# A change to a kernel

A Trainium2 kernel in Tile. Each change is traced through the code before it is run; then its result is given, and at the end why.

## The inputs

From the reference program:

~~~python
D_MODEL = 1024
BATCH = 1
SEQ = 128
DEPTH = 2
DEC_BATCH = 1
DEC_SEQ = 256
PAST_LEN = 128
GRID_W = 64
DN_HEADS = D_MODEL // 128
DN_DK = 128
DN_DV = 128
DN_CHUNK = 64
CONV_K = 3
SC_WIDTH = D_MODEL
ATT_HEADS = D_MODEL // 128
ATT_KV_HEADS = ATT_HEADS // 4
HEAD_DIM = 128
Q_BLOCK = 128
ROPE_THETA = 10000.0
MLP_HIDDEN = 4 * D_MODEL
N_BRANCH = 3
RMS_EPS = 1e-6
IN_SIZES = (DN_HEADS * DN_DK, DN_HEADS * DN_DK, DN_HEADS * DN_DV, DN_HEADS * DN_DV, 2 * DN_HEADS, 2 * DN_HEADS, SC_WIDTH, SC_WIDTH, SC_WIDTH, ATT_HEADS * HEAD_DIM, ATT_KV_HEADS * HEAD_DIM, ATT_KV_HEADS * HEAD_DIM, N_BRANCH * D_MODEL)
IN_TOTAL = sum(IN_SIZES)
kernel_name = "hybrid_flow_prefix_trunk_step"
~~~

The reference program's inputs, by name, type and shape:

~~~text
x_prompt: float32 [1, 128, 1024]
x_sample: float32 [1, 256, 1024]
cache_k: float32 [1, 2, 128, 2, 128]
cache_v: float32 [1, 2, 128, 2, 128]
state_dn: float32 [1, 2, 2, 8, 128, 128]
c: float32 [1, 1024]
c_ctx: float32 [1024]
w_mod: float32 [2, 1024, 6144]
b_mod: float32 [2, 6144]
g_pre_mix: float32 [2, 1024]
g_post_mix: float32 [2, 1024]
g_pre_mlp: float32 [2, 1024]
g_post_mlp: float32 [2, 1024]
w_in: float32 [2, 1024, 11808]
w_conv_dn: float32 [2, 3, 3072]
a_log: float32 [2, 2, 8]
dt_bias: float32 [2, 2, 8]
g_dn_out: float32 [2, 128]
w_conv_sc: float32 [2, 3, 1024]
g_q: float32 [2, 128]
g_k: float32 [2, 128]
w_br_dn: float32 [2, 1024, 1024]
w_br_sc: float32 [2, 1024, 1024]
w_br_att: float32 [2, 1024, 1024]
w_out: float32 [2, 1024, 1024]
w_mlp_up: float32 [2, 1024, 4096]
w_mlp_down: float32 [2, 4096, 1024]
~~~

## The kernel

This version passes the check below. Parts that the changes do not touch are left out, as marked.

~~~python
from contextlib import ExitStack
import numpy as np
import concourse.bass as bass
import concourse.tile as tile
from concourse import mybir
F32 = mybir.dt.float32
F32R = mybir.dt.float32r
AF = mybir.ActivationFunctionType
ALU = mybir.AluOpType
AX = mybir.AxisListType
ADD, SUB, MUL = ALU.add, ALU.subtract, ALU.mult
P = 128
L = 2
H = 8
T = 384
EPS = 1e-6
STREAMS = ((0, 128), (128, 384))
CW = 1088
# ... lines 19 to 24 stand in the diff
    top = ExitStack()
    const = top.enter_context(tc.tile_pool(name="const", bufs=1))
    wp = top.enter_context(tc.tile_pool(name="wp", bufs=3))
    hp = top.enter_context(tc.tile_pool(name="hp", bufs=1))
    tr = top.enter_context(tc.tile_pool(name="tr", bufs=6))
    sm = top.enter_context(tc.tile_pool(name="sm", bufs=1))
    dram = top.enter_context(tc.tile_pool(name="dram", bufs=2, space=bass.MemoryType.DRAM))
    pmm = top.enter_context(tc.tile_pool(name="pmm", bufs=4, space=bass.MemoryType.PSUM))
    pax = top.enter_context(tc.tile_pool(name="pax", bufs=4, space=bass.MemoryType.PSUM))
    def trt(name="tr"):
        return tr.tile([P, T], F32, tag="tr", name=name)
    def mmtile():
        return pmm.tile([P, 512], F32, tag="mm", name="mm")
    def axtile():
        return pax.tile([P, 512], F32, tag="ax", name="ax")
    ident = const.tile([P, P], F32, name="ident")
    ones = const.tile([P, P], F32, name="ones")
    utri = const.tile([P, P], F32, name="utri")
    ltri = const.tile([P, P], F32, name="ltri")
    sel = const.tile([P, 3, 3], F32, name="sel")
    delta = const.tile([P, 2, 3, 32], F32, name="delta")
    rc = const.tile([P, 2, P], F32, name="rc")
    rs = const.tile([P, 2, P], F32, name="rs")
    mhalf = const.tile([P, 48], F32, name="mhalf")
    xe = const.tile([P, 2, 3, P], F32, name="xe")
    csil = const.tile([P, 8, 32], F32, name="csil")
    bmod = const.tile([P, L, 6, 8], F32, name="bmod")
    gn = const.tile([P, L, 4, 8], F32, name="gn")
    mod = const.tile([P, L, 6, 2, 8], F32, name="mod")
    gpre = const.tile([P, L, 2, 2, 8], F32, name="gpre")
    gpost = const.tile([P, L, 2, 2, 8], F32, name="gpost")
    cdn = const.tile([P, L, 24, 3], F32, name="cdn")
    csc = const.tile([P, L, 8, 3], F32, name="csc")
    gdn = const.tile([P, L], F32, name="gdn")
    gqc = const.tile([P, L], F32, name="gqc")
    alog = const.tile([P, L, 16], F32, name="alog")
    dtb = const.tile([P, L, 16], F32, name="dtb")
    gqb = const.tile([P, L, P], F32, name="gqb")
    gkb = const.tile([P, L, P], F32, name="gkb")
    h_hi = [hp.tile([P, T], F32R, tag=f"hh{k}", name=f"hh{k}") for k in range(8)]
    h_lo = [hp.tile([P, T], F32R, tag=f"hl{k}", name=f"hl{k}") for k in range(8)]
    xt = [hp.tile([P, T], F32, tag=f"xt{k}", name=f"xt{k}") for k in range(8)]
    ot = [hp.tile([P, T], F32, tag=f"ot{k}", name=f"ot{k}") for k in range(8)]
    a_hi = [hp.tile([P, T], F32R, tag=f"ah{k}", name=f"ah{k}") for k in range(8)]
    a_lo = [hp.tile([P, T], F32R, tag=f"al{k}", name=f"al{k}") for k in range(8)]
    aacts = list(zip(a_hi, a_lo))
    S = {}
    fetched = {}
    def fetch(key):
        kind = key[0]
        if kind == "w":
            src, n = aps["wf"][key[1], key[2]], 1024
        elif kind == "q":
            src, n = aps["wq"][key[1], key[2], key[3]], 1024
        elif kind == "g":
            src, n = aps["wdg"][key[1], key[2], key[3]], 1024
# ... lines 81 to 89 left out
        hi = wp.tile([P, CW], F32R, tag="wh", name="wh")
        lo = wp.tile([P, CW], F32R, tag="wl", name="wl")
        ACT.copy(hi[:, :n], raw[:, :n])
        DVE.tensor_tensor(out=lo[:, :n], in0=raw[:, :n], in1=hi[:, :n].bitcast(F32), op=SUB)
        fetched[key] = (hi, lo)
    def rsqrt(src, n, tag):
        y = sm.tile([P, n], F32, tag=tag + "y", name=tag + "y", bufs=2)
        t = sm.tile([P, n], F32, tag=tag + "t", name=tag + "t", bufs=2)
        POOL.tensor_tensor(out=y, in0=src, in1=mhalf[:, :n], op=ALU.pow)
        DVE.tensor_tensor(out=t, in0=y, in1=y, op=MUL)
        DVE.tensor_tensor(out=t, in0=t, in1=src, op=MUL)
        DVE.tensor_scalar(out=t, in0=t, scalar1=-0.5, scalar2=1.5, op0=MUL, op1=ADD)
        DVE.tensor_tensor(out=y, in0=y, in1=t, op=MUL)
        return y
# ... lines 104 to 109 left out
    def bcast_rsqrt(ps):
        ms = sm.tile([P, 3], F32, tag="n_ms", name="n_ms", bufs=2)
        DVE.tensor_scalar(out=ms, in0=ps[:, 0:3], scalar1=EPS, scalar2=None, op0=ADD)
# ... lines 113 to 115 left out
        for t in (1, 2):
            DVE.tensor_scalar(out=dg[:, t * P:(t + 1) * P], in0=ident, scalar1=y[:, t:t + 1], scalar2=None, op0=MUL)
        rb = axtile()
        for t in range(3):
            PE.matmul(rb[:, t * P:(t + 1) * P], lhsT=ones, rhs=dg[:, t * P:(t + 1) * P], start=True, stop=True)
        return rb
    def split(k, src):
        ACT.copy(a_hi[k], src)
        POOL.tensor_tensor(out=a_lo[k], in0=src, in1=a_hi[k].bitcast(F32), op=SUB)
    def fm_mm(ps, w, acts, first=True, last=True):
        hi, lo = w
        for k, (ah, al) in enumerate(acts):
            wh, wl = hi[:, k * P:(k + 1) * P], lo[:, k * P:(k + 1) * P]
            PE.matmul(ps[:, :T], lhsT=wh, rhs=ah, start=first and k == 0, stop=False)
            PE.matmul(ps[:, :T], lhsT=wh, rhs=al, start=False, stop=False)
# ... lines 131 to 138 stand in the diff
        def run(ch):
            ps = mmtile()
            fm_mm(ps, ch[0], acts)
            evac(ps)
        G([("w", l, row)], run)
    def TM(kind, l, g, n, evac):
        st = {}
        def half(kh):
            def run(ch):
                hi, lo = ch[0]
                if kh == 0:
                    st["ps"] = [mmtile() for _ in range(3)]
                for t in range(3):
                    ps = st["ps"][t]
                    for k in range(4):
                        kk = kh * 4 + k
                        ah = h_hi[kk][:, t * P:(t + 1) * P]
                        al = h_lo[kk][:, t * P:(t + 1) * P]
                        wh, wl = hi[:, k * n:(k + 1) * n], lo[:, k * n:(k + 1) * n]
                        PE.matmul(ps[:, :n], lhsT=ah, rhs=wh, start=kk == 0, stop=False)
                        PE.matmul(ps[:, :n], lhsT=ah, rhs=wl, start=False, stop=False)
                        PE.matmul(ps[:, :n], lhsT=al, rhs=wh, start=False, stop=kk == 7)
                    if kh == 1:
                        evac(t, ps)
            return run
        G([(kind, l, g, 0)], half(0))
        G([(kind, l, g, 1)], half(1))
    def setup():
        SP.dma_start(csil[:, :, 0:2], aps["cond"])
        for t_, n_ in ((sel, "sel"), (ident, "ident"), (bmod, "bmod"), (gn, "gn")):
            SP.dma_start(t_, aps[n_])
        POOL.memset(csil[:, :, 2:32], 0.0)
        POOL.memset(mhalf, -0.5)
        POOL.memset(ones, 1.0)
        POOL.memset(xe, 0.0)
        th = const.tile([P, 8, 2], F32, name="cth")
        cr = const.tile([P, 8, 2], F32, name="craw")
        DVE.tensor_copy(cr, csil[:, :, 0:2])
        ACT.activation(out=th, in_=cr, func=AF.Tanh, scale=0.5)
        DVE.scalar_tensor_tensor(out=th, in0=th, scalar=1.0, in1=cr, op0=ADD, op1=MUL)
        DVE.tensor_scalar(out=csil[:, :, 0:2], in0=th, scalar1=0.5, scalar2=None, op0=MUL)
    def late_consts():
        for t_, n_ in ((utri, "utri"), (ltri, "ltri"), (delta, "delta"), (rc, "rc"), (rs, "rs"), (cdn, "cdn"),
                       (csc, "csc"), (gdn, "gdn"), (gqc, "gqc")):
            SP.dma_start(t_, aps[n_])
        for t_, n_ in ((alog, "alog"), (dtb, "dtb"), (gqb, "gqb"), (gkb, "gkb")):
            SP.dma_start(t_, aps[n_].partition_broadcast(P))
    def modpiece(l, piece):
        st = {}
        def run_k(k):
            def run(ch):
                raw = ch[0]
                if k == 0:
                    st["ps"] = axtile()
                for j in range(4):
                    PE.matmul(st["ps"][32 * j:32 * j + 32, :256], lhsT=csil[:, k, :],
                              rhs=raw[:, j * 256:(j + 1) * 256], start=k == 0, stop=k == 7,
                              tile_position=(0, 32 * j))
                if k == 7:
                    done()
            return run
        def done():
# ... lines 201 to 237 left out
        ps = axtile() if want_stats else None
# ... lines 239 to 244 left out
    def layer(l):
        st = {}
# ... lines 247 to 252 left out
        def pre_h():
            if l == 0:
                S["xdram"] = aps["x"]
            else:
                xd = S["xdram"] = dram.tile([P, 8, T], F32, name="xd")
                for k in range(8):
                    SP.dma_start(xd[:, k, :], xt[k])
            make_h(l, 0, S["pre"])
        def open_mixer():
            es = st["es"] = ExitStack()
            mk = lambda n, b=1: es.enter_context(tc.tile_pool(name=n + str(l), bufs=b))
            st["kq"] = mk("kq", 2)
            at = st["at"] = mk("at")
            st["dn"] = mk("dn")
            st["KTp"] = at.tile([P, 2, P], F32, name="KTp")
            st["KTs"] = at.tile([P, 2, T], F32, name="KTs")
            st["V"] = at.tile([P, 4, 2, P], F32, name="V")
            st["cq"] = at.tile([P, 2, P], F32, name="cq")
            st["sq"] = at.tile([P, 2, P], F32, name="sq")
            SP.dma_start(st["KTs"][:, :, 0:P], aps["ckT"][l])
            SP.dma_start(st["V"][:, 3], aps["cv"][l])
            gq = gqb[:, l:l + 1, :].to_broadcast([P, 2, P])
            POOL.tensor_tensor(out=st["cq"], in0=rc, in1=gq, op=MUL)
            POOL.tensor_tensor(out=st["sq"], in0=rs, in1=gq, op=MUL)
            st["bt"] = sm.tile([P, 2, 8, 3], F32, tag="bt", name="bt")
            st["z"] = sm.tile([P, 2, 8, 3], F32, tag="z", name="z")
        def rope(dst, t1, u):
            d, a, b = (v.rearrange("p n (x h m) -> p n x h m", x=2, h=2) for v in (dst, t1, u))
            for hf in range(2):
                for n in range(dst.shape[1]):
                    DVE.tensor_tensor(out=d[:, n, :, hf], in0=a[:, n, :, hf], in1=b[:, n, :, 1 - hf], op=ADD)
        def evac_k(t, ps):
            at = st["at"]
            ss = at.tile([P, 2], F32, tag="kss", name="kss", bufs=2)
            for kv in range(2):
                junk = trt("junk")
                ACT.activation(out=junk[:, :P], in_=ps[:, kv * P:(kv + 1) * P], func=AF.Square,
                               accum_out=ss[:, kv:kv + 1])
            DVE.tensor_scalar(out=ss, in0=ss, scalar1=1.0 / P, scalar2=EPS, op0=MUL, op1=ADD)
            r = rsqrt(ss, 2, "k_")
            kn = trt("kn")
            knv = kn[:, :256].rearrange("p (n d) -> p n d", n=2)
            for kv in range(2):
                DVE.scalar_tensor_tensor(out=knv[:, kv], in0=ps[:, kv * P:(kv + 1) * P], scalar=r[:, kv:kv + 1],
                                         in1=gkb[:, l, :], op0=MUL, op1=MUL)
            ACT.activation(out=st["bt"][:, :, :, t], in_=ps[:, 256:272].rearrange("p (d h) -> p d h", d=2),
                           func=AF.Tanh, scale=0.5)
            if t == 0:
                SP.dma_start(aps["nk"][l], knv)
                src = knv
            else:
                t1 = trt("kt1")
                u = trt("ku")
                t1v, uv = (v[:, :256].rearrange("p (n d) -> p n d", n=2) for v in (t1, u))
                POOL.tensor_tensor(out=t1v, in0=knv, in1=rc[:, t - 1:t, :].to_broadcast([P, 2, P]), op=MUL)
                DVE.tensor_tensor(out=uv, in0=knv, in1=rs[:, t - 1:t, :].to_broadcast([P, 2, P]), op=MUL)
                rope(knv, t1v, uv)
                src = knv
            ps2 = axtile()
            for kv in range(2):
                PE.transpose(ps2[:, kv * P:(kv + 1) * P], src[:, kv, :], ident)
# ... lines 314 to 324 left out
        def gates():
            C = lambda n: sm.tile([P, 48], F32, tag=n, name=n)
            z = st["z"].rearrange("p d h t -> p (d h t)")
            bt = st["bt"].rearrange("p d h t -> p (d h t)")
# ... lines 329 to 352 left out
            gc, dl, gl = C("gc"), C("dl"), C("gl")
# ... lines 354 to 360 left out
            ps2 = axtile()
# ... lines 362 to 364 left out
            scr = dram.tile([48, P], F32, name="scr")
# ... lines 366 to 374 left out
        def evac_qkv(h, which):
            def run(ps):
                kq = st["kq"]
                c = trt("c")
                conv(ps[:, :T], cdn[:, l, 8 * which + h, :], c, 0)
                th = trt("th")
                ACT.activation(out=th, in_=c, func=AF.Tanh, scale=0.5)
                if which < 2:
                    d = kq.tile([P, T], F32, tag="QT" if which == 0 else "KT", name="QK")
                else:
                    d = trt("vt")
                DVE.scalar_tensor_tensor(out=d, in0=th, scalar=1.0, in1=c, op0=ADD, op1=MUL)
                pt = axtile()
                for t in range(3):
                    PE.transpose(pt[:, t * P:(t + 1) * P], d[:, t * P:(t + 1) * P], ident)
                if which < 2:
                    ss = kq.tile([P, 3], F32, tag="ssq" if which == 0 else "ssk", name="ss")
                    for t in range(3):
                        junk = trt("junk")
                        ACT.activation(out=junk[:, :P], in_=pt[:, t * P:(t + 1) * P], func=AF.Square,
                                       accum_out=ss[:, t:t + 1])
                    st[("QT", "KT")[which], h] = d
                    st[("ssq", "ssk")[which], h] = ss
                if which > 0:
                    tok = kq.tile([P, 3, P], F32, tag="Kt" if which == 1 else "Vt", name="tok")
                    ACT.copy(tok.rearrange("p t d -> p (t d)"), pt[:, :T])
                    st[("", "Kt", "Vt")[which], h] = tok
            return run
        def evac_dg(g):
            def run(t, ps):
                kq = st["kq"]
                if t == 0:
                    st["sg", g] = kq.tile([P, 3, 256], F32, tag="sg", name="sg", bufs=1)
                th = trt("gth")
                ACT.activation(out=th[:, :256], in_=ps[:, :256], func=AF.Tanh, scale=0.5)
# ... lines 410 to 448 stand in the diff
                PE.matmul(pg[:, s], lhsT=KT[:, s], rhs=KT[:, s], start=True, stop=True)
# ... lines 450 to 504 stand in the diff
                    for j, (d, t) in enumerate(probs):
                        PE.matmul(pz[:, j * P:(j + 1) * P], lhsT=NT[:, d, t, :], rhs=src[:, d, t, :],
                                  start=True, stop=True)
# ... lines 508 to 513 stand in the diff
                    PE.matmul(pk[:, j * P:(j + 1) * P], lhsT=KT[:, t * P:(t + 1) * P], rhs=Sx[:, d, :],
                              start=True, stop=True)
                for j, (d, t) in enumerate(probs):
                    DVE.scalar_tensor_tensor(out=R[:, d, t, :], in0=pk[:, j * P:(j + 1) * P],
                                             scalar=cS[:, d, t:t + 1], in1=R[:, d, t, :], op0=MUL, op1=ADD)
# ... lines 519 to 525 stand in the diff
            pS = axtile()
            for j, (d, t) in enumerate(first + prompt):
                PE.matmul(pS[:, j * P:(j + 1) * P], lhsT=Kt[:, t, :], rhs=vd[:, j, :], start=True, stop=True)
            S1 = W("S1", [2, P])
            for j, (d, t) in enumerate(first):
                DVE.scalar_tensor_tensor(out=S1[:, d, :], in0=S0[:, d, :], scalar=egl[:, d, t:t + 1],
                                         in1=pS[:, j * P:(j + 1) * P], op0=MUL, op1=ADD)
# ... lines 533 to 540 stand in the diff
                for d in range(2):
                    PE.matmul(s, lhsT=E[:, d, t, :], rhs=Y[:, d, t, :], start=d == 0, stop=t == 0 and d == 1)
                if t:
# ... lines 544 to 566 stand in the diff
                at = st["at"]
                if t == 0:
                    st["qss", g] = at.tile([P, 3, 2], F32, tag="qss", name="qss", bufs=2)
                    st["qT", g] = at.tile([P, 2, T], F32, tag="qT", name="qT", bufs=1)
                ss = st["qss", g]
                for hh in range(2):
                    junk = trt("junk")
                    ACT.activation(out=junk[:, :P], in_=ps[:, hh * P:(hh + 1) * P], func=AF.Square,
                                   accum_out=ss[:, t, hh:hh + 1])
                q = trt("q")
                qv = q[:, :256].rearrange("p (n d) -> p n d", n=2)
                pv = ps[:, :256].rearrange("p (n d) -> p n d", n=2)
                if t == 0:
                    ACT.copy(qv, pv)
                else:
                    u = trt("qu")
                    uv = u[:, :256].rearrange("p (n d) -> p n d", n=2)
                    DVE.tensor_tensor(out=qv, in0=pv, in1=st["cq"][:, t - 1:t, :].to_broadcast([P, 2, P]), op=MUL)
                    DVE.tensor_tensor(out=uv, in0=pv, in1=st["sq"][:, t - 1:t, :].to_broadcast([P, 2, P]), op=MUL)
                    rope(qv, qv, uv)
                ps2 = axtile()
                for hh in range(2):
                    PE.transpose(ps2[:, hh * P:(hh + 1) * P], qv[:, hh, :], ident)
                ACT.copy(st["qT", g][:, :, t * P:(t + 1) * P], ps2[:, :256].rearrange("p (n d) -> p n d", n=2))
            return run
        def attn_scale(g):
            at = st["at"]
            ss = st["qss", g].rearrange("p t n -> p (t n)")
            ms = at.tile([P, 6], F32, tag="qms", name="qms", bufs=2)
            DVE.tensor_scalar(out=ms, in0=ss, scalar1=1.0 / P, scalar2=EPS, op0=MUL, op1=ADD)
            r = rsqrt(ms, 6, "q_")
# ... lines 598 to 609 stand in the diff
                n = P if t == 0 else T
                ps = axtile()
                PE.matmul(ps[:, :n], lhsT=qT[:, hh, t * P:(t + 1) * P],
                          rhs=st["KTp"][:, kv, :] if t == 0 else st["KTs"][:, kv, :], start=True, stop=True)
                m1, s1 = mx[:, t:t + 1], smx[:, t:t + 1]
                DVE.tensor_reduce(out=m1, in_=ps[:, :n], axis=AX.X, op=ALU.max)
                DVE.tensor_scalar(out=m1, in0=m1, scalar1=sc[:, t, hh:hh + 1], scalar2=-1.0, op0=MUL, op1=MUL)
# ... lines 617 to 637 stand in the diff
                if which == 0:
                    c = st["scx"] = kq.tile([P, T], F32, tag="scx", name="scx", bufs=1)
                    ACT.copy(c, ps[:, :T])
                elif which == 1:
                    p = trt("scp")
                    DVE.tensor_tensor(out=p, in0=ps[:, :T], in1=st["scx"], op=MUL)
                    c = st["scc"] = kq.tile([P, T], F32, tag="scc", name="scc", bufs=1)
                    conv(p, csc[:, l, f, :], c, 0)
                else:
                    y = trt("scy")
# ... lines 648 to 657 stand in the diff
            def run(ps):
                th, mix = st["gth", f], xt[f]
                if first:
                    DVE.scalar_tensor_tensor(out=mix, in0=th, scalar=1.0, in1=ps[:, :T], op0=ADD, op1=MUL)
                else:
                    DVE.scalar_tensor_tensor(out=th, in0=th, scalar=1.0, in1=ps[:, :T], op0=ADD, op1=MUL)
                    POOL.tensor_tensor(out=mix, in0=mix, in1=th, op=ADD)
            return run
        def split_mix(f):
            DVE.tensor_scalar(out=xt[f], in0=xt[f], scalar1=0.5, scalar2=None, op0=MUL)
            split(f, xt[f])
        if l == 0:
            X(setup)
            X(pre0)
            items.extend(modpiece(0, 1) + modpiece(0, 0))
            X(late_consts)
        X(pre_h)
        X(open_mixer)
        TM("k", l, 0, 272, evac_k)
        TM("k", l, 1, 272, evac_v)
        X(gates)
        def qkv(h):
# ... lines 680 to 719 stand in the diff
        m2 = list(spread)
        def more(n):
            for _ in range(min(n, len(m2))):
                items.append(m2.pop(0))
        for f in range(8):
            merge(f, W_BRDN, 0, False)
            more(2)
        for f in range(8):
            X(split_mix, f)
        def reload_x():
            for k in range(8):
                SP.dma_start(xt[k], S["xdram"][:, k, :])
        X(reload_x)
# ... lines 733 to 748 left out
        def evac_up(k):
            def run(ps):
                r, u = trt("relu"), trt("u2")
                ACT.activation(out=r, in_=ps[:, :T], func=AF.Relu)
                DVE.tensor_tensor(out=u, in0=ps[:, :T], in1=r, op=MUL)
                hi, lo = st["u"][k]
                ACT.copy(hi, u)
                POOL.tensor_tensor(out=lo, in0=u, in1=hi.bitcast(F32), op=SUB)
            return run
        def down(m, hf):
            w = W_DOWN + 4 * m + 2 * hf
            box = {}
            def run(j):
                def go(ch):
                    if j == 0:
                        box["ps"] = mmtile()
                    ps = box["ps"]
                    fm_mm(ps, ch[0], st["u"][8 * j:8 * j + 8], j == 0, j == 1)
                    if j == 1:
                        if hf == 0:
                            ACT.copy(ot[m], ps[:, :T])
                        else:
                            DVE.tensor_tensor(out=ot[m], in0=ps[:, :T], in1=ot[m], op=ADD)
                            post_evac(l, 1, m, ot[m])
                return go
# ... lines 774 to 781 left out
        def end():
# ... lines 783 to 785 left out
            else:
                residual(False)
                for k in range(8):
                    SP.dma_start(aps["y"][:, k, :], xt[k])
        X(end)
    for l in range(L):
        layer(l)
    order = [key for keys, _ in items for key in keys]
    nxt = used = 0
    ahead = 2
    for keys, fn in items:
        used += len(keys)
        while nxt < min(len(order), used + ahead):
# ... lines 799 to 804 stand in the diff
    c = {"ident": np.eye(P, dtype=np.float32)}
    c["utri"] = (i[:, None] <= i[None, :]).astype(np.float32)
    c["ltri"] = (i[:, None] >= i[None, :]).astype(np.float32)
    sel = np.zeros((P, 3, 3), np.float32)
# ... lines 809 to 811 left out
    delta = np.zeros((P, 2, 3, 32), np.float32)
    for p in range(P):
        delta[p, 0, :, p % 32] = 1.0
        delta[p, 1, :, 31 - p % 32] = 1.0
    c["delta"] = delta
# ... lines 817 to 829 left out
def layout(d):
# ... lines 831 to 851 left out
    dq, dk, dv, dg, db, da, sb, scg, sx, aq, ak, av, mg = np.split(
# ... lines 853 to 857 left out
    dn = a["w_mlp_down"].reshape(L, 4, 8, P, 8, P).transpose(0, 4, 1, 3, 2, 5).reshape(L, 32, P, 1024)
# ... lines 859 to 865 left out
def kernel(**inputs):
# ... lines 867 to 870 left out
    aps = {k[3:]: nc.dram_tensor(k, v.shape, mybir.dt.from_np(v.dtype), kind="ExternalInput").ap()
           for k, v in arrays.items()}
    for k, s in OUTS.items():
        aps[k] = nc.dram_tensor(f"out_{k}", s, F32, kind="ExternalOutput").ap()
# ... lines 875 to 881 left out
~~~

## The check

Each version is built for the chip and then run in the instruction-level simulator with its race detector on. The run must end, and the outputs must be finite and agree with the reference within bounds. A version can fail by a data race, a semaphore race, a deadlock, NaN or inf, wrong values, a read of memory that it has not written, or a refusal by the build. The simulator fills memory that was never written with NaN and refuses most reads of bytes that still belong to an earlier tile. Tile gives a tile its slot at its first write; tiles of one tag take their slots in the order in which the code first writes them, while other ready work may be reordered; a deadlock over slots is found when the kernel is built.

## Change 1, to the kernel above

~~~diff
--- before.py
+++ after.py
@@ -19,6 +19,8 @@
 W_DK, W_DQ, W_DV, W_SB, W_SCG, W_SX, W_MG = 0, 8, 16, 24, 32, 40, 48
 W_BRDN, W_BRSC, W_BRATT, W_OUT, W_UP, W_DOWN = 72, 80, 88, 96, 104, 136
 NW = 168
+RATE_A = 4
+RATE_B = 2
 def build(tc, aps):
     nc = tc.nc
     PE, ACT, DVE, POOL, SP = nc.tensor, nc.scalar, nc.vector, nc.gpsimd, nc.sync
@@ -131,8 +133,28 @@
             PE.matmul(ps[:, :T], lhsT=wl, rhs=ah, start=False, stop=last and k == 7)
     hacts = list(zip(h_hi, h_lo))
     items = []
+    threads = []
+    done = set()
     def X(fn, *a):
         items.append(((), lambda _: fn(*a)))
+    def advance(th, n):
+        for _ in range(n):
+            try:
+                next(th[0])
+            except StopIteration:
+                threads.remove(th)
+                done.add(th[2])
+                return False
+        return True
+    def START(name, rate, gen, *a):
+        items.append(((), lambda _: threads.append([gen(*a), rate, name])))
+    def JOIN(*names):
+        def run(_):
+            for name in names:
+                while name not in done:
+                    for th in list(threads):
+                        advance(th, 1)
+        items.append(((), run))
     def G(keys, fn):
         items.append((tuple(keys), fn))
     def FM(l, row, acts, evac):
@@ -410,39 +432,35 @@
                 DVE.scalar_tensor_tensor(out=st["sg", g][:, t, :], in0=th[:, :256], scalar=1.0, in1=ps[:, :256],
                                          op0=ADD, op1=MUL)
             return run
-        def delta_head(h):
-            dn, kq = st["dn"], st["kq"]
-            KT, QT, Kt, Vt = st["KT", h], st["QT", h], st["Kt", h], st["Vt", h]
-            ssk, ssq = st["ssk", h], st["ssq", h]
-            sel3 = lambda v: v.rearrange("p (d h t) -> p d h t", d=2, h=8)[:, :, h, :]
-            gc, egc, edl, egl = (sel3(st[n]) for n in ("gc", "egc", "edl", "egl"))
-            bt = st["bt"][:, :, h, :]
+        sel3 = lambda v, h: v.rearrange("p (d h t) -> p d h t", d=2, h=8)[:, :, h, :]
+        def rows(h):
+            return st["scr"].rearrange("(d h t) f -> d h t f", d=2, h=8)[:, h]
+        def delta_a(h):
+            while ("KT", h) not in st or ("Vt", h) not in st:
+                yield
+            dn = st["dn"]
             W = lambda n, s, b=1: dn.tile([P] + s, F32, tag=n, name=n, bufs=b)
-            S0 = W("S0", [2, P])
-            SP.dma_start(S0, aps["st"][l, h])
+            KT, QT, ssk = st["KT", h], st["QT", h], st["ssk", h]
+            gc, egc, bt = sel3(st["gc"], h), sel3(st["egc"], h), st["bt"][:, :, h, :]
             E = W("E", [2, 3, P], 2)
-            SP.dma_start(E.rearrange("p d t f -> p d (t f)"),
-                         st["scr"].rearrange("(d h t) f -> d h (t f)", d=2, h=8)[:, h, :].partition_broadcast(P))
-            Qe = W("Qe", [2, 2, P])
-            ACT.activation(out=Qe, in_=E[:, :, 1:3, :], func=AF.Exp)
-            for d in range(2):
-                POOL.tensor_tensor(out=Qe[:, d], in0=Qe[:, d], in1=QT[:, P:T].rearrange("p (t f) -> p t f", t=2),
-                                   op=MUL)
+            SP.dma_start(E.rearrange("p d t f -> p d (t f)"), rows(h).rearrange("d t f -> d (t f)").partition_broadcast(P))
+            kk = W("kk", [3], 2)
+            DVE.tensor_scalar(out=kk, in0=ssk, scalar1=4 * EPS, scalar2=None, op0=ADD)
+            rk = rsqrt(kk, 3, "rk_")
+            rk2 = W("rk2", [3], 2)
+            DVE.reciprocal(out=rk2, in_=kk)
+            cM, cS, cV = W("cM", [2, 3], 2), W("cS", [2, 3], 2), W("cV", [2, 3], 2)
+            bc = lambda v: v.unsqueeze(1).to_broadcast([P, 2, 3])
+            DVE.scalar_tensor_tensor(out=cM, in0=bt, scalar=-0.5, in1=bc(rk2), op0=MUL, op1=MUL)
+            DVE.scalar_tensor_tensor(out=cV, in0=bt, scalar=0.25, in1=bc(rk), op0=MUL, op1=MUL)
+            DVE.tensor_tensor(out=cS, in0=cM, in1=egc, op=MUL)
+            yield
             for d in range(2):
                 DVE.tensor_tensor(out=E[:, d], in0=E[:, d], in1=gc[:, d, :].unsqueeze(2).to_broadcast([P, 3, P]),
                                   op=SUB)
             ACT.activation(out=E, in_=E, func=AF.Abs)
             ACT.activation(out=E, in_=E, func=AF.Exp, scale=-1.0)
-            kk = W("kk", [3])
-            DVE.tensor_scalar(out=kk, in0=ssk, scalar1=4 * EPS, scalar2=None, op0=ADD)
-            rk = rsqrt(kk, 3, "rk_")
-            rk2 = W("rk2", [3])
-            DVE.reciprocal(out=rk2, in_=kk)
-            cM, cS, cV = W("cM", [2, 3]), W("cS", [2, 3]), W("cV", [2, 3])
-            bc = lambda v: v.unsqueeze(1).to_broadcast([P, 2, 3])
-            DVE.scalar_tensor_tensor(out=cM, in0=bt, scalar=-0.5, in1=bc(rk2), op0=MUL, op1=MUL)
-            DVE.scalar_tensor_tensor(out=cV, in0=bt, scalar=0.25, in1=bc(rk), op0=MUL, op1=MUL)
-            DVE.tensor_tensor(out=cS, in0=cM, in1=egc, op=MUL)
+            yield
             pg, pq = axtile(), axtile()
             for t in range(3):
                 s = slice(t * P, (t + 1) * P)
@@ -450,55 +468,82 @@
             for t in range(3):
                 s = slice(t * P, (t + 1) * P)
                 PE.matmul(pq[:, s], lhsT=KT[:, s], rhs=QT[:, s], start=True, stop=True)
+            while h and ("nt", h - 1) not in done:
+                yield
             M = W("M", [2, 3, P])
             for d in range(2):
                 for t in range(3):
                     DVE.scalar_tensor_tensor(out=M[:, d, t, :], in0=pg[:, t * P:(t + 1) * P],
                                              scalar=cM[:, d, t:t + 1], in1=E[:, d, t, :], op0=MUL, op1=MUL)
+                yield
             for d in range(2):
                 DVE.tensor_tensor(out=E[:, d].rearrange("p t f -> p (t f)"), in0=pq[:, :T],
                                   in1=E[:, d].rearrange("p t f -> p (t f)"), op=MUL)
-                sg = 1 if d == 0 else -1
-                POOL.affine_select(out=E[:, d], in_=E[:, d], compare_op=ALU.is_ge, fill=0.0, base=0,
-                                   pattern=[[0, 3], [sg, P]], channel_multiplier=-sg)
-            Mc, Xc, Pr, MB = (W(n, [2, 3, 32]) for n in ("Mc", "Xc", "Pr", "MB"))
+            yield
+            Mc, Pr, MB = (W(n, [2, 3, 32]) for n in ("Mc", "Pr", "MB"))
+            Xc = W("Xc", [2, 3, 32], 2)
             for q in range(4):
                 s = slice(32 * q, 32 * q + 32)
                 POOL.tensor_copy(Mc[s, 0], M[s, 0, :, s])
                 POOL.tensor_copy(Mc[s, 1, :, ::-1], M[s, 1, :, s])
+            POOL.tensor_copy(Pr, delta)
+            DVE.tensor_copy(Xc[:, :, :, 0], delta[:, :, :, 0])
+            yield
             for q in range(4):
                 s = slice(32 * q, 32 * q + 32)
                 POOL.memset(M[s, 0, :, 32 * q:], 0.0)
                 POOL.memset(M[s, 1, :, :32 * q + 32], 0.0)
-            POOL.tensor_copy(Pr, delta)
-            DVE.tensor_copy(Xc[:, :, :, 0], delta[:, :, :, 0])
+            for d in range(2):
+                sg = 1 if d == 0 else -1
+                POOL.affine_select(out=E[:, d], in_=E[:, d], compare_op=ALU.is_ge, fill=0.0, base=0,
+                                   pattern=[[0, 3], [sg, P]], channel_multiplier=-sg)
+            yield
             f6 = lambda v: v.rearrange("p d t c -> p (d t) c")
             for i in range(1, 32):
                 DVE.stream_shuffle(out=MB[:, 0, :, 0:i], in_=Mc[:, 0, :, 0:i], mask=[i] * 32)
                 DVE.stream_shuffle(out=MB[:, 1, :, 0:i], in_=Mc[:, 1, :, 0:i], mask=[31 - i] * 32)
                 DVE.tensor_tensor(out=f6(Pr)[:, :, 0:i], in0=f6(MB)[:, :, 0:i], in1=f6(Xc)[:, :, 0:i], op=MUL)
                 DVE.tensor_reduce(out=f6(Xc)[:, :, i], in_=f6(Pr)[:, :, 0:i + 1], axis=AX.X, op=ADD)
+                yield
+            st["dn", h] = (E, cS, cV, M, Xc)
+        def delta_b(h):
+            dn = st["dn"]
+            W = lambda n, s, b=1: dn.tile([P] + s, F32, tag=n, name=n, bufs=b)
+            E, cS, cV, M, Xc = st["dn", h]
+            KT, QT, Kt, Vt, ssq = (st[n, h] for n in ("KT", "QT", "Kt", "Vt", "ssq"))
+            edl, egl = sel3(st["edl"], h), sel3(st["egl"], h)
             for q in range(4):
                 s = slice(32 * q, 32 * q + 32)
                 POOL.tensor_copy(xe[s, 0, :, s], Xc[s, 0])
                 POOL.tensor_copy(xe[s, 1, :, s], Xc[s, 1, :, ::-1])
+            S0 = W("S0", [2, P])
+            SP.dma_start(S0, aps["st"][l, h])
+            Qe = W("Qe", [2, 2, P])
+            SP.dma_start(Qe.rearrange("p d t f -> p d (t f)"),
+                         rows(h)[:, 1:3, :].rearrange("d t f -> d (t f)").partition_broadcast(P))
+            R, Rp, Y = W("R", [2, 3, P]), W("Rp", [2, 3, P]), W("Y", [2, 3, P])
+            for d in range(2):
+                DVE.tensor_tensor(out=R[:, d], in0=Vt, in1=cV[:, d, :].unsqueeze(2).to_broadcast([P, 3, P]), op=MUL)
+            yield
             NT = W("NT", [2, 3, P])
             for d in range(2):
                 pn = axtile()
                 for t in range(3):
                     PE.matmul(pn[:, t * P:(t + 1) * P], lhsT=M[:, d, t, :], rhs=xe[:, d, t, :], start=True, stop=True)
                 ACT.copy(NT[:, d].rearrange("p t f -> p (t f)"), pn[:, :T])
-            R, Rp, Y = W("R", [2, 3, P]), W("Rp", [2, 3, P]), W("Y", [2, 3, P])
+            done.add(("nt", h))
+            ACT.activation(out=Qe, in_=Qe, func=AF.Exp)
             for d in range(2):
-                DVE.tensor_tensor(out=R[:, d], in0=Vt, in1=cV[:, d, :].unsqueeze(2).to_broadcast([P, 3, P]), op=MUL)
+                POOL.tensor_tensor(out=Qe[:, d], in0=Qe[:, d], in1=QT[:, P:T].rearrange("p (t f) -> p t f", t=2),
+                                   op=MUL)
+            yield
             def solve(probs):
-                n = len(probs)
                 pr = axtile()
-                v3 = lambda v: v[:, :n * P].rearrange("p (n f) -> p n f", n=n)
                 for j, (d, t) in enumerate(probs):
                     PE.matmul(pr[:, j * P:(j + 1) * P], lhsT=xe[:, d, t, :], rhs=R[:, d, t, :], start=True, stop=True)
                 for j, (d, t) in enumerate(probs):
                     ACT.copy(Rp[:, d, t, :], pr[:, j * P:(j + 1) * P])
+                yield
                 src = Rp
                 for it in range(3):
                     pz = axtile()
@@ -508,6 +553,7 @@
                     for j, (d, t) in enumerate(probs):
                         DVE.tensor_tensor(out=Y[:, d, t, :], in0=pz[:, j * P:(j + 1) * P], in1=Rp[:, d, t, :], op=ADD)
                     src = Y
+                    yield
             def kstate(probs, Sx):
                 pk = axtile()
                 for j, (d, t) in enumerate(probs):
@@ -519,7 +565,8 @@
             first, second = ((0, 1), (1, 2)), ((0, 2), (1, 1))
             prompt = ((0, 0), (1, 0))
             kstate(first, S0)
-            solve(first + prompt)
+            yield
+            yield from solve(first + prompt)
             vd = W("vd", [4, P])
             for j, (d, t) in enumerate(first + prompt):
                 ACT.mul(vd[:, j, :], Y[:, d, t, :], edl[:, d, t:t + 1])
@@ -533,8 +580,12 @@
             so = W("so", [2, P])
             ACT.copy(so.rearrange("p d f -> p (d f)"), pS[:, 2 * P:4 * P])
             SP.dma_start(aps["ns"][l, h], so)
+            yield
             kstate(second, S1)
-            solve(second)
+            yield
+            yield from solve(second)
+            while ("sg", h // 2) not in st:
+                yield
             po = axtile()
             for t in range(3):
                 s = po[:, t * P:(t + 1) * P]
@@ -544,23 +595,26 @@
                     for d in range(2):
                         Sx = S0 if (d, t) in first else S1
                         PE.matmul(s, lhsT=Qe[:, d, t - 1, :], rhs=Sx[:, d, :], start=False, stop=d == 1)
-            ro = W("ro", [3])
+            ro = W("ro", [3], 2)
             for t in range(3):
                 junk = trt("junk")
                 ACT.activation(out=junk[:, :P], in_=po[:, t * P:(t + 1) * P], func=AF.Square,
                                accum_out=ro[:, t:t + 1])
-            eq = W("eq", [3])
+            yield
+            eq = W("eq", [3], 2)
             DVE.tensor_scalar(out=eq, in0=ssq, scalar1=EPS * P, scalar2=4 * EPS * EPS * P, op0=MUL, op1=ADD)
             DVE.scalar_tensor_tensor(out=ro, in0=ro, scalar=1.0 / P, in1=eq, op0=MUL, op1=ADD)
             r = rsqrt(ro, 3, "ro_")
-            od = W("od", [3, P])
+            od = trt("od")
             sg = st["sg", h // 2]
             for t in range(3):
-                DVE.scalar_tensor_tensor(out=od[:, t, :], in0=po[:, t * P:(t + 1) * P], scalar=r[:, t:t + 1],
+                s = slice(t * P, (t + 1) * P)
+                DVE.scalar_tensor_tensor(out=od[:, s], in0=po[:, s], scalar=r[:, t:t + 1],
                                          in1=sg[:, t, (h % 2) * P:(h % 2 + 1) * P], op0=MUL, op1=MUL)
+            yield
             pt = axtile()
             for t in range(3):
-                PE.transpose(pt[:, t * P:(t + 1) * P], od[:, t, :], ident)
+                PE.transpose(pt[:, t * P:(t + 1) * P], od[:, t * P:(t + 1) * P], ident)
             DVE.tensor_scalar(out=ot[h], in0=pt[:, :T], scalar1=gdn[:, l:l + 1], scalar2=0.5, op0=MUL, op1=MUL)
         def evac_q(g):
             def run(t, ps):
@@ -598,12 +652,17 @@
             sc = at.tile([P, 3, 2], F32, tag="qsc", name="qsc", bufs=2)
             DVE.tensor_scalar(out=sc.rearrange("p t n -> p (t n)"), in0=r, scalar1=P ** -0.5, scalar2=None, op0=MUL)
             st["qsc", g] = sc
+        def attn():
+            for h in range(8):
+                while ("qsc", h // 2) not in st:
+                    yield
+                yield from attn_head(h)
         def attn_head(h):
             at = st["at"]
             g, hh, kv = h // 2, h % 2, h // 4
             qT, sc = st["qT", g], st["qsc", g]
             PT = at.tile([P, 3, 256], F32, tag="PT", name="PT")
-            PT0 = at.tile([P, P], F32, tag="PT0", name="PT0")
+            PT0 = trt("PT0")
             mx = at.tile([P, 3], F32, tag="mx", name="mx", bufs=2)
             smx = at.tile([P, 3], F32, tag="smx", name="smx", bufs=2)
             for t in range(3):
@@ -617,21 +676,24 @@
                 p = trt("p")
                 ACT.activation(out=p[:, :n], in_=ps[:, :n], func=AF.Exp, bias=m1, scale=sc[:, t, hh:hh + 1],
                                accum_out=s1)
+                yield
                 DVE.reciprocal(out=s1, in_=s1)
                 DVE.tensor_scalar(out=p[:, :n], in0=p[:, :n], scalar1=s1, scalar2=None, op0=MUL)
                 ps2 = axtile()
                 for c in range(n // P):
                     PE.transpose(ps2[:, c * P:(c + 1) * P], p[:, c * P:(c + 1) * P], ident)
                 if t == 0:
-                    ACT.copy(PT0, ps2[:, :P])
+                    ACT.copy(PT0[:, :P], ps2[:, :P])
                 else:
                     ACT.copy(PT[:, :, (t - 1) * P:t * P], ps2[:, :T].rearrange("p (c f) -> p c f", c=3))
+                yield
             po = axtile()
-            PE.matmul(po[:, 0:P], lhsT=st["V"][:, 0, kv, :], rhs=PT0, start=True, stop=True)
+            PE.matmul(po[:, 0:P], lhsT=st["V"][:, 0, kv, :], rhs=PT0[:, :P], start=True, stop=True)
             for c in range(3):
                 PE.matmul(po[:, P:T], lhsT=st["V"][:, (3, 1, 2)[c], kv, :], rhs=PT[:, c, :], start=c == 0, stop=c == 2)
             ACT.copy(a_hi[h], po[:, :T])
             DVE.tensor_tensor(out=a_lo[h], in0=po[:, :T], in1=a_hi[h].bitcast(F32), op=SUB)
+            yield
         def evac_sc(f, which):
             def run(ps):
                 kq = st["kq"]
@@ -648,10 +710,10 @@
                     DVE.tensor_tensor(out=y, in0=ps[:, :T], in1=st["scc"], op=MUL)
                     split(f, y)
             return run
-        def evac_mg(f):
+        def evac_mg(f, keep=False):
             def run(ps):
                 kq = st["kq"]
-                th = st["gth", f] = kq.tile([P, T], F32, tag="mg", name="mgth", bufs=2)
+                th = st["gth", f] = xt[f] if keep else kq.tile([P, T], F32, tag="mg", name="mgth", bufs=2)
                 ACT.activation(out=th, in_=ps[:, :T], func=AF.Tanh, scale=0.5)
             return run
         def evac_y(f, first):
@@ -680,40 +742,46 @@
             FM(l, W_DK + h, hacts, evac_qkv(h, 1))
             FM(l, W_DQ + h, hacts, evac_qkv(h, 0))
             FM(l, W_DV + h, hacts, evac_qkv(h, 2))
-        fills = []
-        def qgroup(g):
-            TM("q", l, g, 256, evac_q(g))
-            X(attn_scale, g)
-            X(attn_head, 2 * g)
-            X(attn_head, 2 * g + 1)
         def merge(f, wrow, br, first):
-            FM(l, W_MG + 8 * br + f, hacts, evac_mg(f))
+            if not first:
+                FM(l, W_MG + 8 * br + f, hacts, evac_mg(f))
             FM(l, wrow + f, aacts, evac_y(f, first))
         def scf(f):
             FM(l, W_SCG + f, hacts, evac_sc(f, 0))
             FM(l, W_SX + f, hacts, evac_sc(f, 1))
             FM(l, W_SB + f, hacts, evac_sc(f, 2))
-        for g in range(4):
-            fills.append((3, lambda g=g: qgroup(g)))
-        for f in range(8):
-            fills.append((2, lambda f=f: merge(f, W_BRATT, 2, True)))
-        for f in range(8):
-            fills.append((3, lambda f=f: scf(f)))
-        for f in range(8):
-            fills.append((2, lambda f=f: merge(f, W_BRSC, 1, False)))
-        total = sum(c for c, _ in fills)
-        done, fi = 0, 0
+        def qgroup(g):
+            TM("q", l, g, 256, evac_q(g))
+            X(attn_scale, g)
         qkv(0)
-        for h in range(8):
-            if h % 2 == 0:
+        START(("at", l), 4, attn)
+        fills = [(2, lambda g=g: qgroup(g)) for g in range(4)]
+        fills += [(1, lambda f=f: FM(l, W_MG + 16 + f, hacts, evac_mg(f, True))) for f in range(8)]
+        fills.append((0, lambda: JOIN(("at", l))))
+        fills += [(1, lambda f=f: merge(f, W_BRATT, 2, True)) for f in range(8)]
+        fills += [(3, lambda f=f: scf(f)) for f in range(8)]
+        fills += [(2, lambda f=f: merge(f, W_BRSC, 1, False)) for f in range(8)]
+        total = sum(c for c, _ in fills) + 21 + 8
+        used, fi = 0, 0
+        for h in range(9):
+            if h < 8:
+                START(("da", l, h), RATE_A, delta_a, h)
+            if h:
+                START(("db", l, h - 1), RATE_B, delta_b, h - 1)
+            if h % 2 == 1:
+                used += 2
                 TM("g", l, h // 2, 256, evac_dg(h // 2))
-            X(delta_head, h)
-            if h < 7:
-                qkv(h + 1)
-            while fi < len(fills) and (done < total * (h + 1) / 8 or h == 7):
-                done += fills[fi][0]
+            while fi < len(fills) and (used + 3 < total * (h + 1) / 8.6 or h == 8):
+                used += fills[fi][0]
                 fills[fi][1]()
                 fi += 1
+            if h:
+                JOIN(("db", l, h - 1))
+            if h < 8:
+                if h < 7:
+                    used += 3
+                    qkv(h + 1)
+                JOIN(("da", l, h))
         spread = modpiece(l, 2) + modpiece(l, 3) + modpiece(l, 4)
         for f in range(8):
             X(lambda f=f: split(f, ot[f]))
@@ -799,6 +867,9 @@
             fetch(order[nxt])
             nxt += 1
         fn([fetched.pop(k) for k in keys])
+        if keys:
+            for th in list(threads):
+                advance(th, th[1])
     top.close()
 def constants():
     i = np.arange(P)
~~~

### Trace

1. Hunks in order.
- `RATE_A`, `RATE_B`: generator steps per weight item.
- `advance`, `START`, `JOIN`: Python generators interleave instruction issue.
- `delta_head` splits into `delta_a` and `delta_b`. `kk`, `rk2`, `cM`, `cS`, `cV`, `Xc`, `ro`, `eq` get 2 slots. `Qe` has its own DMA. `od` moves to tag `tr` (6 slots). `pg`, `pq`, `po` (tag `ax`, 4 slots) now live across yields.
- `attn` generator; `PT0` moves to `tr`; yields inside `attn_head`.
- `evac_mg(keep)` writes the gate into `xt[f]`.
- New schedule of fills, `START` and `JOIN`.
- Main loop advances threads after every keyed item.

2. Item order for h=0. `total` = 8+8+0+8+24+16+29 = 93; bound 93/8.6 = 10.8. Fills run while `used + 3 < 10.8`: used 0, 2, 4, 6, so qgroup 0 to 3 all land at h=0. Order: qkv(0), START at, START da0, then q0a, q0b, scale0, q1a, q1b, scale1, q2a, q2b and so on. After each keyed item `attn` advances 4, then `delta_a(0)` advances 4. `X` items have no keys and advance nothing.

3. `delta_a(0)` step count. Step 1 ends after `cS`, 2 after the Exp, 3 writes `pg`, `pq` and M[0], 4 M[1], 5 reads `pq` into E, 6 Mc, 7 masks, then 31 shuffle steps. After q0a steps 1 to 4 run, after q0b steps 5 to 8. Between them `evac_q` takes three `ps2` ax tiles while `pq` is held. `pg` is free and two other slots rotate, so this stretch closes.

4. `attn` step count. After q0a and q0b `("qsc", 0)` is absent, so all 8 steps idle. `attn_head` has 7 yields: Exp t0, copy t0, Exp t1, copy t1, Exp t2, copy t2, po. After q1a it runs steps 1 to 4 of head 0. After q1b it runs steps 5 to 7 of head 0 and step 1 of head 1. After q2a steps 2 to 5 of head 1; after q2b steps 6, 7 and then head 2 step 1 and 2.

5. Does `qT` with `bufs=1` survive this? `evac_q(g)` at t == 0 does `st["qT", g] = at.tile(..., tag="qT", bufs=1)` and writes it in `ACT.copy(st["qT", g][...], ps2...)` inside q1b. The slot is freed only when every reader of `qT` group 0 has finished. Those readers include the score matmuls `PE.matmul(ps[:, :n], lhsT=qT[:, hh, ...])` of head 0 (t=2) and head 1 (t=0,1,2), which are issued after q1b. In the passing order both heads came before the next `TM("q")`. Now the ACT copy into qT1 waits on later-issued PE work. That alone is resolved if the scheduler can hoist those matmuls; the next steps test whether it can.

6. The ax slots. Tiles of one tag are first written in code order. In q1b, `evac_q` takes `ps2 = axtile()` for t=0, 1, 2: call them A, B, C. Each is read only by the ACT copy into qT1, so none is released before qT1 has its slot. One of the four ax slots is left.
- Head 0, t=2: score `ps` takes slot four; released after reduce and Exp.
- Its `ps2` takes slot four; released after the copy into PT.
- `po` takes it; released after `a_hi`, `a_lo`.
- Head 1, t=0 score, `ps2`, and so on, each one at a time.
In code order `delta_a(0)` is in its shuffle loop and takes no ax tile. So head 1 could run serially through one slot, unless another ax tile stands in between in code order.

7. What stands between? After head 1 step 1 comes item q2a (after `attn_scale(1)`): `half(0)` takes three `mmtile()` only. Then head 1 steps 2 to 5 follow: `ps2` t0, score t1, `ps2` t1, score t2. The score t2 matmul is the last reader of qT0, and it comes before q2b's ax tiles. On ax alone the chain gets through. The q2a `mm` tiles need q1's three released; `evac_q` reads them before the transposes, so they do not depend on qT1.

8. `attn_scale(1)` reads `qss` (2 slots) and writes `qsc` slot 2; independent of qT1. `PT` has one slot: head 1's first write waits for head 0's `po` matmuls, which precede it. `mx`, `smx` have 2 slots. These close.

9. The `tr` tag, 6 slots. Head 0's `PT0` is first written at step 2 and held until `po` at step 7. In q1b: junk, junk, q per t, plus u for t>0; `q` is released after its transposes into A, B, C, which all get slots. Then `p` tiles rotate. Weight `fetch` allocates `raw` in lines left out. `tr` does not block here.

10. Group 2. q2b takes A', B', C' on ax, waiting for qT2, which needs qT1's readers (heads 2, 3) done. qT1 is written once head 1's last score ends, freeing A, B, C. After q2b: head 1 steps 6, 7, head 2 steps 1, 2. Item q3a, then head 2 steps 3 to 6. Item q3b then takes three more ax tiles A'', B'', C''. Head 2 step 7 and all of head 3's score matmuls come after q3b in code.

11. Count at q3b. A', B', C' are held until qT2 gets the slot, which needs head 3's score matmuls (`g = 3 // 2 = 1`, readers of qT1). A'' takes the fourth slot and is read only by the copy into qT3, which waits behind qT2. B'' needs a fifth ax slot. Head 2's `po` and head 3's score tiles are first written after B'' and C'' in code order, so they cannot take a slot first. The cycle: head 3 score waits on an ax slot, the slots wait on the qT2 copy, qT2 waits on head 3's score. No schedule breaks it, and it is met while the kernel is built.

12. Remaining places. `evac_mg(keep)` then `evac_y(first)` computes in place on `xt[f]`, after `pre_h` has used or saved x; legal DVE operands, one PSUM input. `Qe` DMA reads rows t=1,2 of `scr`, written in `gates`. `xe` is rewritten by `delta_b(h)` after `JOIN` of `db h-1`. `M` waits for `("nt", h-1)`. `sg` with one slot is rewritten at h=3 while `delta_b(2)` only needs group 1; `db1` was joined earlier. Python level: in `JOIN`, `list(threads)` is a copy, so removal is safe. The space change is small: `od` and `PT0` leave, `Xc` gains 768 bytes.

13. Weighing. The slot cycle of step 11 between `qT` (`bufs=1`) and the four ax slots in layer 0, h=0 is certain by the tag-order rule and arises at build time, before any simulated fault. The forecast is a deadlock.

Verdict before the run: it deadlocks (chance of passing: 4 in 100).

### Result

The version deadlocked.

~~~text
DeadlockException: Deadlock detected!
Tile S0_3041 (needed by I-3042, InstDMACopy from kernel.py::520) is waiting for a slot of tag 'S0' (without tag= or offset=, a tile's tag is its name) of pool 'dn0' (bufs=1); all of that tag's slots are held by S0_2164.
Tile E_3002 (needed by I-3003, InstDMACopy from kernel.py::446) is waiting for a slot of tag 'E' (without tag= or offset=, a tile's tag is its name) of pool 'dn0' (bufs=2); all of that tag's slots are held by E_2125, E_942.
Tile Qe_3043 (needed by I-3044, InstDMACopy from kernel.py::522) is waiting for a slot of tag 'Qe' (without tag= or offset=, a tile's tag is its name) of pool 'dn0' (bufs=1); all of that tag's slots are held by Qe_2166.
Tile qT_1443 (needed by I-1453, InstTensorCopy from kernel.py::644) is waiting for a slot of tag 'qT' (without tag= or offset=, a tile's tag is its name) of pool 'at0' (bufs=1); all of that tag's slots are held by qT_1215.
Tile Pr_3106 (needed by I-3117, InstTensorCopy from kernel.py::489) is waiting for a slot of tag 'Pr' (without tag= or offset=, a tile's tag is its name) of pool 'dn0' (bufs=1); all of that tag's slots are held by Pr_2278.
Tile Xc_3888 (needed by I-3898, InstTensorCopy from kernel.py::490) is waiting for a slot of tag 'Xc' (without tag= or offset=, a tile's tag is its name) of pool 'dn0' (bufs=2); all of that tag's slots are held by Xc_2280, Xc_3108.
Tile ax_1707 (needed by I-1708, InstMatmult from kernel.py::643) is waiting for a slot of tag 'ax' (without tag= or offset=, a tile's tag is its name) of pool 'pax' (bufs=4); all of that tag's slots are held by ax_1450, ax_1478, ax_1506, ax_1679.
Tile qsc_1792 (needed by I-1793, InstTensorScalarPtr from kernel.py::653) is waiting for a slot of tag 'qsc' (without tag= or offset=, a tile's tag is its name) of pool 'at0' (bufs=2); all of that tag's slots are held by qsc_1337, qsc_1564.
[cut]
~~~

## Trying a fix

Step 11 found it: `qT_1443` (group 2) awaits `qT_1215` (group 1); `ax_1450`, `ax_1478`, `ax_1506`, `ax_1679` fill tag `ax` before `ax_1707`. The printed `S0`, `E`, `Qe`, `qsc` waits likely follow; the message is cut. Each `TM("q")` must follow the previous group's last reader.

~~~diff
--- before.py
+++ after.py
@@ -469,5 +469,5 @@
                 s = slice(t * P, (t + 1) * P)
                 PE.matmul(pq[:, s], lhsT=KT[:, s], rhs=QT[:, s], start=True, stop=True)
-            while h and ("nt", h - 1) not in done:
+            while h and ("nt", l, h - 1) not in done:
                 yield
             M = W("M", [2, 3, P])
@@ -532,5 +532,5 @@
                     PE.matmul(pn[:, t * P:(t + 1) * P], lhsT=M[:, d, t, :], rhs=xe[:, d, t, :], start=True, stop=True)
                 ACT.copy(NT[:, d].rearrange("p t f -> p (t f)"), pn[:, :T])
-            done.add(("nt", h))
+            done.add(("nt", l, h))
             ACT.activation(out=Qe, in_=Qe, func=AF.Exp)
             for d in range(2):
@@ -658,4 +658,6 @@
                     yield
                 yield from attn_head(h)
+                if h % 2:
+                    done.add(("qa", l, h // 2))
         def attn_head(h):
             at = st["at"]
@@ -752,4 +754,6 @@
             FM(l, W_SB + f, hacts, evac_sc(f, 2))
         def qgroup(g):
+            if g:
+                JOIN(("qa", l, g - 1))
             TM("q", l, g, 256, evac_q(g))
             X(attn_scale, g)
~~~

Both heads of group `g - 1` are now issued before group `g` writes `qT`, with no added buffer. The `nt` names lacked `l`, so layer 1 would have skipped its wait before writing `M`; that is mended too. `JOIN` cannot spin, because `attn_scale(g - 1)` precedes it. The remaining risk is a second slot cycle among `po`, `pg`, `pq`, `p`, `PT0` and `od`, or a left-out line; counted, each stays within its slots. Chance of passing: 80 in 100.

The patched version passed the check.

The run confirms the pair of edits together; neither was tested alone, and the patched version was not run on a chip. The patch removes the slot cycle, at the price that the heads of query groups 0 to 2, six of the eight, are again issued before the next query group. "Each `TM("q")` must follow" is too strong: `half(0)` writes no `qT`, so the `JOIN` could stand before `half(1)`, untested. That `JOIN` also advances `delta_a(0)`.

## Why change 1 failed

Two rules decide. Tiles of one tag are first written in code order, as the check's description says, and a slot returns only after the last use of the tile that holds it. The kernel before the change issued both `attn_head` calls right after `attn_scale` in `qgroup`, so every reader of a `qT` came before the next group's write.

On a chip. The build stops while the instructions are being ordered, so no program exists and nothing reaches a chip.

The trace in hindsight. The forecast was right, and steps 10 and 11 decided it. The counts in steps 2, 4 and 10 hold: 93, 10.8, four groups at h=0, 7 yields per head.

Step 12's "`M` waits for `("nt", h-1)`" is false for layer 1. `done` is created once and the key has no `l`, so layer 0 already satisfies it. The patched version adds `l` to the key; what the old key would do by itself was not run.

Step 9 rested on left-out `fetch` lines, and step 12 on left-out lines of `gates`. Step 8 checked `qsc` for group 1 only; group 3's tile also waits. Step 7 overcounts: `pmm` has four slots, so the three `mm` tiles of q2a need two of q1's released, not three; its conclusion stands.

To carry over. When a change moves the readers of a tile past the write of a later tile that needs its slot, count the tiles of any other tag that cannot be released until that later tile, or one behind it, is written (here three for the next instance, and the fourth and fifth for the one after). If they fill that tag's slots, and the late readers need a slot of it that comes later in code order, the build deadlocks.
